# Start-up of the first layer: `first_pair`, its weight loading and splitting, and the order of its opening work

A Trainium2 kernel in Tile, reviewed for correctness before it was run.

## The reference

~~~python
import jax
import jax.numpy as jnp
from jax import lax
import numpy as np
D_MODEL = 1024
BATCH = 1
SEQ = 512
DEPTH = 2
CTX_LEN = 256
GRID_W = 64
EPS = 1e-6
F32 = jnp.float32
ATT_HEADS = 8
ATT_KV_HEADS = 2
ATT_GROUP = ATT_HEADS // ATT_KV_HEADS
HEAD_DIM = 64
WINDOW = 128
WBLK = 128
ROPE_BASE = 10000.0
ROPE_AXIS_DIM = HEAD_DIM // 2
ROPE_FREQS = ROPE_AXIS_DIM // 2
GLA_HEADS = 4
GLA_DK = 64
GLA_DV = 128
GLA_RANK = 16
GLA_TAU = 16.0
RET_HEADS = 4
RET_DK = 64
RET_DV = 128
CHUNK = 64
N_BRANCH = 3
BRANCH_W = ATT_HEADS * HEAD_DIM
D_FF = 2816
CONV_W = 3
IN_SIZES = (
    ATT_HEADS * HEAD_DIM, ATT_KV_HEADS * HEAD_DIM, ATT_KV_HEADS * HEAD_DIM,
    GLA_HEADS * GLA_DK, GLA_HEADS * GLA_DK, GLA_HEADS * GLA_DV, GLA_HEADS * GLA_DV,
    2 * GLA_RANK,
    RET_HEADS * RET_DK, RET_HEADS * RET_DK, RET_HEADS * RET_DV, RET_HEADS * RET_DV,
    N_BRANCH * D_MODEL,
)
D_IN = sum(IN_SIZES)
kernel_name = 'hybrid_parallel_mixer_dit'
def heads(a, n):
    return a.reshape(*a.shape[:-1], n, a.shape[-1] // n)
def rms_norm(a, g):
    af = a.astype(F32)
    y = af * lax.rsqrt(jnp.mean(af * af, axis=-1, keepdims=True) + EPS)
    return (y * g.astype(F32)).astype(a.dtype)
def split_in(z):
    idx = [int(i) for i in np.cumsum(IN_SIZES)[:-1]]
    return jnp.split(z, idx, axis=-1)
def axial_rope_tables(n_tokens):
    rows = n_tokens // GRID_W
    row = jnp.repeat(jnp.arange(rows, dtype=F32), GRID_W)
    col = jnp.tile(jnp.arange(GRID_W, dtype=F32), rows)
    inv = ROPE_BASE ** (-jnp.arange(ROPE_FREQS, dtype=F32) * 2.0 / ROPE_AXIS_DIM)
    ang = jnp.stack([row[:, None] * inv, col[:, None] * inv], axis=1)
    return jnp.cos(ang), jnp.sin(ang)
def axial_rope(a, cos, sin):
    af = a.astype(F32).reshape(*a.shape[:-1], 2, 2, ROPE_FREQS)
    a1, a2 = af[..., 0, :], af[..., 1, :]
    c = cos[None, :, None]
    s = sin[None, :, None]
    out = jnp.stack([a1 * c - a2 * s, a2 * c + a1 * s], axis=-2)
    return out.reshape(a.shape).astype(a.dtype)
def window_attention(q, k, v, kc, vc, sink):
    B, T, H, D = q.shape
    L = kc.shape[1]
    nb = T // WBLK
    scale = D ** -0.5
    qb = q.reshape(B, nb, WBLK, ATT_KV_HEADS, ATT_GROUP, D)
    def band(a):
        ap = jnp.pad(a, ((0, 0), (WBLK, WBLK), (0, 0), (0, 0)))
        return jnp.concatenate(
            [ap[:, j * WBLK:j * WBLK + T].reshape(B, nb, WBLK, ATT_KV_HEADS, D) for j in range(3)], axis=2)
    kb, vb = band(k), band(v)
    slot = jnp.arange(3 * WBLK)
    rel = slot[None, :] - WBLK - jnp.arange(WBLK)[:, None]
    kpos = jnp.arange(nb)[:, None] * WBLK - WBLK + slot[None, :]
    mask = (jnp.abs(rel) <= WINDOW)[None] & ((kpos >= 0) & (kpos < T))[:, None, :]
    s_loc = jnp.einsum('bnihgd,bnshd->bnhgis', qb, kb).astype(F32) * scale
    s_loc = jnp.where(mask[None, :, None, None], s_loc, -jnp.inf)
    s_ctx = jnp.einsum('bnihgd,bchd->bnhgic', qb, kc).astype(F32) * scale
    s_sink = jnp.broadcast_to(sink.astype(F32).reshape(1, 1, ATT_KV_HEADS, ATT_GROUP, 1, 1),
                              s_loc.shape[:-1] + (1,))
    p = jax.nn.softmax(jnp.concatenate([s_loc, s_ctx, s_sink], axis=-1), axis=-1).astype(v.dtype)
    o = (jnp.einsum('bnhgis,bnshd->bnihgd', p[..., :3 * WBLK], vb)
         + jnp.einsum('bnhgic,bchd->bnihgd', p[..., 3 * WBLK:3 * WBLK + L], vc))
    return o.reshape(B, T, H * D)
def context_attention(qc, kc, vc, sink):
    B, L, H, D = qc.shape
    qg = qc.reshape(B, L, ATT_KV_HEADS, ATT_GROUP, D)
    s = jnp.einsum('bihgd,bjhd->bhgij', qg, kc).astype(F32) * D ** -0.5
    s_sink = jnp.broadcast_to(sink.astype(F32).reshape(1, ATT_KV_HEADS, ATT_GROUP, 1, 1), s.shape[:-1] + (1,))
    p = jax.nn.softmax(jnp.concatenate([s, s_sink], axis=-1), axis=-1).astype(vc.dtype)
    o = jnp.einsum('bhgij,bjhd->bihgd', p[..., :L], vc)
    return o.reshape(B, L, H * D)
def chunk_scan(q, k, v, g, s0):
    B, T, H, K = q.shape
    V = v.shape[-1]
    n = T // CHUNK
    q, k, v, g = (a.astype(F32).reshape(B, n, CHUNK, H, a.shape[-1]) for a in (q, k, v, g))
    b = jnp.cumsum(g, axis=2)
    b_last = b[:, :, -1]
    q_in = q * jnp.exp(b)
    k_in = k * jnp.exp(-b)
    lower = jnp.tril(jnp.ones((CHUNK, CHUNK), dtype=bool))
    att = jnp.where(lower, jnp.einsum('bnihk,bnjhk->bnhij', q_in, k_in), 0.0)
    o_intra = jnp.einsum('bnhij,bnjhv->bnihv', att, v)
    k_end = k * jnp.exp(b_last[:, :, None] - b)
    ds = jnp.einsum('bnjhk,bnjhv->bnhkv', k_end, v)
    def step(S, inp):
        dec, d = inp
        return S * jnp.exp(dec)[..., None] + d, S
    s_fin, s_start = lax.scan(step, s0.astype(F32), (jnp.moveaxis(b_last, 1, 0), jnp.moveaxis(ds, 1, 0)))
    s_start = jnp.moveaxis(s_start, 0, 1)
    o = o_intra + jnp.einsum('bnihk,bnhkv->bnihv', q_in, s_start)
    return o.reshape(B, T, H, V), s_fin
def bidir_scan(lat, ctx_in):
    q, k, v, gf, gb = lat
    qc, kc, vc, gcf, gcb = ctx_in
    B, _, H, K = q.shape
    zero = jnp.zeros((B, H, K, v.shape[-1]), F32)
    oc_f, sc_f = chunk_scan(qc, kc, vc, gcf, zero)
    oc_b, sc_b = chunk_scan(*(jnp.flip(a, 1) for a in (qc, kc, vc, gcb)), zero)
    o_f, _ = chunk_scan(q, k, v, gf, sc_f)
    o_b, _ = chunk_scan(*(jnp.flip(a, 1) for a in (q, k, v, gb)), sc_b)
    return o_f + jnp.flip(o_b, 1), oc_f + jnp.flip(oc_b, 1)
def conv_ffn(h, w_up, conv_w, conv_b, w_down):
    u = h @ w_up
    u = lax.conv_general_dilated(u, conv_w[:, None, :], window_strides=(1,), padding=((1, 1),),
                                 dimension_numbers=('NWC', 'WIO', 'NWC'),
                                 feature_group_count=u.shape[-1]) + conv_b
    a, bv = jnp.split(u, 2, axis=-1)
    return (jax.nn.silu(a) * bv) @ w_down
def token_mixers(h, hc, w_in, q_norm_g, k_norm_g, sink, gla_gate_w, gla_gate_b, gla_norm_g,
                 ret_log_decay, ret_norm_g, w_branch, w_out, cos, sin, with_ctx):
    (aq, ak, av, gq, gk, gv, gr, ga, rq, rk, rv, rg, mg) = split_in(h @ w_in)
    (caq, cak, cav, cgq, cgk, cgv, cgr, cga, crq, crk, crv, crg, cmg) = split_in(hc @ w_in)
    qa = axial_rope(rms_norm(heads(aq, ATT_HEADS), q_norm_g), cos, sin)
    ka = axial_rope(rms_norm(heads(ak, ATT_KV_HEADS), k_norm_g), cos, sin)
    kca = rms_norm(heads(cak, ATT_KV_HEADS), k_norm_g)
    vca = heads(cav, ATT_KV_HEADS)
    o_a = window_attention(qa, ka, heads(av, ATT_KV_HEADS), kca, vca, sink)
    def gla_inputs(q, k, v, a):
        lr = heads(a, 2)
        log_a = jax.nn.log_sigmoid(
            (jnp.einsum('btzr,zrk->btzk', lr, gla_gate_w) + gla_gate_b).astype(F32)) / GLA_TAU
        return (heads(q, GLA_HEADS) * GLA_DK ** -0.5, heads(k, GLA_HEADS), heads(v, GLA_HEADS),
                heads(log_a[:, :, 0], GLA_HEADS), heads(log_a[:, :, 1], GLA_HEADS))
    o_g, oc_g = bidir_scan(gla_inputs(gq, gk, gv, ga), gla_inputs(cgq, cgk, cgv, cga))
    log_gamma = -jnp.exp(ret_log_decay.astype(F32))
    def ret_inputs(q, k, v, rotate):
        q = heads(q, RET_HEADS)
        k = heads(k, RET_HEADS) * RET_DK ** -0.5
        if rotate:
            q, k = axial_rope(q, cos, sin), axial_rope(k, cos, sin)
        return (q, k, heads(v, RET_HEADS),
                jnp.broadcast_to(log_gamma[0][:, None], q.shape),
                jnp.broadcast_to(log_gamma[1][:, None], q.shape))
    o_r, oc_r = bidir_scan(ret_inputs(rq, rk, rv, True), ret_inputs(crq, crk, crv, False))
    def gated_out(o, g, norm_g, n):
        y = rms_norm(o, norm_g) * jax.nn.silu(heads(g, n)).astype(F32)
        return y.reshape(g.shape).astype(g.dtype)
    def merge(oa, og, orr, m):
        ys = jnp.einsum('btzw,zwd->btzd', jnp.stack([oa, og, orr], axis=2), w_branch)
        return jnp.sum(jax.nn.sigmoid(heads(m, N_BRANCH)) * ys, axis=2) @ w_out
    y = merge(o_a, gated_out(o_g, gr, gla_norm_g, GLA_HEADS), gated_out(o_r, rg, ret_norm_g, RET_HEADS), mg)
    if not with_ctx:
        return y, None
    qca = rms_norm(heads(caq, ATT_HEADS), q_norm_g)
    yc = merge(context_attention(qca, kca, vca, sink),
               gated_out(oc_g, cgr, gla_norm_g, GLA_HEADS),
               gated_out(oc_r, crg, ret_norm_g, RET_HEADS), cmg)
    return y, yc
def setup_inputs(seed: int = 0) -> dict:
    key = jax.random.key(seed)
    ks = jax.random.split(key, 24)
    D = D_MODEL
    def nrm(k, shape, scale):
        return jax.random.normal(k, shape, F32) * scale
    ret_base = jnp.log(-jnp.log(1.0 - 2.0 ** (-5.0 - jnp.arange(RET_HEADS, dtype=F32))))
    return {
        'x': nrm(ks[0], (BATCH, SEQ, D), 1.0),
        'c': nrm(ks[1], (BATCH, D), 1.0),
        'ctx': nrm(ks[2], (BATCH, CTX_LEN, D), 1.0),
        'c_ctx': nrm(ks[3], (D,), 1.0),
        'ada_w': nrm(ks[4], (DEPTH, D, 6 * D), 0.5 * D ** -0.5),
        'ada_b': nrm(ks[5], (DEPTH, 6 * D), 0.02),
        'norm1_g': 1.0 + nrm(ks[6], (DEPTH, D), 0.05),
        'norm2_g': 1.0 + nrm(ks[7], (DEPTH, D), 0.05),
        'w_in': nrm(ks[8], (DEPTH, D, D_IN), D ** -0.5),
        'attn_q_norm_g': 1.0 + nrm(ks[9], (DEPTH, HEAD_DIM), 0.05),
        'attn_k_norm_g': 1.0 + nrm(ks[10], (DEPTH, HEAD_DIM), 0.05),
        'attn_sink': nrm(ks[11], (DEPTH, ATT_HEADS), 0.5),
        'gla_gate_w': nrm(ks[12], (DEPTH, 2, GLA_RANK, GLA_HEADS * GLA_DK), GLA_RANK ** -0.5),
        'gla_gate_b': nrm(ks[13], (DEPTH, 2, GLA_HEADS * GLA_DK), 0.1),
        'gla_out_norm_g': 1.0 + nrm(ks[14], (DEPTH, GLA_DV), 0.05),
        'ret_log_decay': ret_base[None, None, :] + nrm(ks[15], (DEPTH, 2, RET_HEADS), 0.1),
        'ret_out_norm_g': 1.0 + nrm(ks[16], (DEPTH, RET_DV), 0.05),
        'w_branch': nrm(ks[17], (DEPTH, N_BRANCH, BRANCH_W, D), BRANCH_W ** -0.5),
        'w_out': nrm(ks[18], (DEPTH, D, D), D ** -0.5),
        'ffn_up': nrm(ks[19], (DEPTH, D, 2 * D_FF), D ** -0.5),
        'ffn_conv_w': nrm(ks[20], (DEPTH, CONV_W, 2 * D_FF), CONV_W ** -0.5),
        'ffn_conv_b': nrm(ks[21], (DEPTH, 2 * D_FF), 0.02),
        'ffn_down': nrm(ks[22], (DEPTH, D_FF, D), D_FF ** -0.5),
    }
def reference(x, c, ctx, c_ctx, ada_w, ada_b, norm1_g, norm2_g, w_in, attn_q_norm_g, attn_k_norm_g,
              attn_sink, gla_gate_w, gla_gate_b, gla_out_norm_g, ret_log_decay, ret_out_norm_g,
              w_branch, w_out, ffn_up, ffn_conv_w, ffn_conv_b, ffn_down):
    cos, sin = axial_rope_tables(x.shape[1])
    for l in range(DEPTH):
        with_ctx = l < DEPTH - 1
        mod = (jax.nn.silu(c) @ ada_w[l] + ada_b[l])[:, None, :]
        mod_c = jax.nn.silu(c_ctx) @ ada_w[l] + ada_b[l]
        sh1, sc1, gt1, sh2, sc2, gt2 = jnp.split(mod, 6, axis=-1)
        csh1, csc1, cgt1, csh2, csc2, cgt2 = jnp.split(mod_c, 6, axis=-1)
        h = rms_norm(x, norm1_g[l]) * (1.0 + sc1) + sh1
        hc = rms_norm(ctx, norm1_g[l]) * (1.0 + csc1) + csh1
        y, yc = token_mixers(h, hc, w_in[l], attn_q_norm_g[l], attn_k_norm_g[l], attn_sink[l],
                             gla_gate_w[l], gla_gate_b[l], gla_out_norm_g[l], ret_log_decay[l],
                             ret_out_norm_g[l], w_branch[l], w_out[l], cos, sin, with_ctx)
        x = x + gt1 * y
        h2 = rms_norm(x, norm2_g[l]) * (1.0 + sc2) + sh2
        x = x + gt2 * conv_ffn(h2, ffn_up[l], ffn_conv_w[l], ffn_conv_b[l], ffn_down[l])
        if with_ctx:
            ctx = ctx + cgt1 * yc
            hc2 = rms_norm(ctx, norm2_g[l]) * (1.0 + csc2) + csh2
            ctx = ctx + cgt2 * conv_ffn(hc2, ffn_up[l], ffn_conv_w[l], ffn_conv_b[l], ffn_down[l])
    return x
_drawn_inputs = setup_inputs
def setup_inputs(seed=0):
    import zlib
    import numpy as np
    out = dict(_drawn_inputs(seed))
    spreads = {}
    factors = {'attn_q_norm_g': 8.0,
     'attn_k_norm_g': 8.0,
     'attn_sink': 8.0,
     'gla_gate_b': 7.836,
     'gla_out_norm_g': 7.313,
     'ret_out_norm_g': 7.05,
     'ffn_conv_b': 6.754,
     'norm2_g': 2.982}
    for name, (base, spread) in spreads.items():
        noise = np.random.default_rng([zlib.crc32(name.encode()), seed]).standard_normal(out[name].shape)
        drawn = base * np.exp(spread * noise) if base else spread * noise
        out[name] = jnp.asarray(drawn.astype(out[name].dtype))
    for name, factor in factors.items():
        out[name] = (out[name] * factor).astype(out[name].dtype)
    return out
~~~

## The kernel before

This version passed the check below.

Parts that the change does not touch are left out, as marked.

~~~python
from contextlib import ExitStack
from collections import deque
import numpy as np
import concourse.bass as bass
import concourse.tile as tile
from concourse import mybir
F32 = mybir.dt.float32
F32R = mybir.dt.float32r
AF = mybir.ActivationFunctionType
ALU = mybir.AluOpType
AX = mybir.AxisListType
PSUM = bass.MemoryType.PSUM
DRAM = bass.MemoryType.DRAM
L, D, KD = 2, 1024, 8
TL, TC = 512, 256
TA = TL + TC
DFF = 2816
NFF = DFF // 128
EPS = 1e-6
BIG = 3.0e38
NEG = -1.0e30
GROUPS = [(0, 8), (8, 15), (15, 22)]
CON = {}
# ... lines 24 to 29 left out
NCON = _n
SML = {}
# ... lines 32 to 37 left out
NSML = _n
# ... lines 39 to 73 left out
def pack(a):
    A = {k: np.asarray(v) for k, v in a.items()}
# ... lines 76 to 78 left out
    def units(w):
        K, N = w.shape
        return w.reshape(K // 128, 128, N // 128, 128).transpose(2, 1, 0, 3)
    def wide(w):
        K, N = w.shape
# ... lines 84 to 95 left out
    s["qg"] = np.tile(A["attn_q_norm_g"].T, (2, 1))
    s["kg"] = np.tile(A["attn_k_norm_g"].T, (2, 1))
# ... lines 98 to 133 left out
SHAPES = {
# ... lines 135 to 141 left out
U_AQ, U_AK, U_AV, U_GQ, U_GK, U_GR = 0, 4, 5, 6, 8, 10
U_RQ, U_RK, U_RG, U_MG = 14, 16, 18, 22
SWAP = [(i + 16) % 32 for i in range(32)]
FNEXT = {4: 5, 5: 0, 0: 1, 1: 2, 2: 3}
BNEXT = {5: 4, 4: 3, 3: 2, 2: 1, 1: 0}
FORDER = [4, 5, 0, 1, 2, 3]
BORDER = [5, 4, 3, 2, 1, 0]
def staged(items, stages):
    for r in range(len(items) + len(stages) - 1):
        for n, f in enumerate(stages):
            if 0 <= r - n < len(items):
                f(items[r - n])
                yield
RATE = [(1.198, 2.0, 0.693, 0.817), (1.26, 1.65, 0.655, 1.08)]
LAG = [{'add': 2.4, 'parts': 0.4, 'low': 1.8, 'newton': 1.6, 'rs': 4.2, 'keys': 10.4, 'hi2': 5.0, 'lo2': 1.5}, {'add': 3.6, 'parts': 0.2, 'low': 0.8, 'newton': 1.6, 'rs': 2.2, 'keys': 6.8, 'hi2': 4.2, 'lo2': 2.3}]
FRONT = {256: 1.0, 512: 0.7}
# ... lines 158 to 167 left out
class Wide(Job):
    def __init__(self, src, h, t0, evac, share=None):
        Job.__init__(self, src, h, [(0, TA)], evac, m=256, share=share)
        self.t0, self.wide, self.kp = t0, True, 2
def cost(cols):
    return 3 * sum((b - a) / 512.0 * 0.216 for a, b in cols)
class Norm:
# ... lines 175 to 180 left out
    def square(self, k, wait):
# ... lines 182 to 184 left out
        self.n += 1
        sq = p.tP("sq")
        nc.scalar.activation(out=sq[:, 0:w], in_=self.x(k)[:, a:b], func=AF.Square)
        if self.n == 1:
            self.acc = sq
            return
        if self.n < 8:
            nc.vector.tensor_tensor(out=self.acc[:, 0:w], in0=self.acc[:, 0:w], in1=sq[:, 0:w], op=ALU.add)
            return
        def f():
            ps = p.pm()
            nt = w // 128
            for t in range(nt):
                for v in (self.acc, sq):
                    nc.tensor.matmul(ps[:, 2 * t:2 * t + 2], v[:, 128 * t:128 * t + 128], p.c("ones"),
                                     start=(v is self.acc), stop=(v is sq))
            self.rs = p.smp.tile([128, 6], F32, name="rs", tag="nsm")
            nc.scalar.activation(out=self.rs[:, 0:nt], in_=ps[:, 0:2 * nt].rearrange("p (t u) -> p t u", u=2)[:, :, 0],
# ... lines 203 to 212 left out
    def steps(self):
# ... lines 214 to 218 left out
        for t in range((self.b - self.a) // 128):
            nc.tensor.transpose(p.nps[:, o + t * 128:o + t * 128 + 128], self.rs[:, t:t + 1].to_broadcast([128, 128]), p.c("ident"))
        nv = [int(lo >= TL) for lo, hi in self.segs]
        A = p.smp.tile([128, 8, 2], F32, name="A", tag="A")
        hs = {}
        mod = lambda t, v: p.mod[self.l][:, t, v:v + 1]
        def first(k):
            if k > 7:
                return
            h = hs[k] = self.room(k) if self.room else p.t3("h")
            for v, (lo, hi) in zip(nv, self.segs):
                nc.vector.scalar_tensor_tensor(out=h[:, lo:hi], in0=self.x(k)[:, lo:hi], scalar=A[:, k, v:v + 1],
                                               in1=pb(lo, hi), op0=ALU.mult, op1=ALU.mult)
                nc.scalar.activation(out=p.hh[:, k, lo:hi], in_=h[:, lo:hi], func=AF.Identity, bias=mod(self.sh0 + k, v))
                if k % 2:
                    nc.scalar.activation(out=h[:, lo:hi], in_=h[:, lo:hi], func=AF.Identity, bias=mod(self.sh0 + k, v))
        yield
        if self.tag:
            p.need(self.tag)
        for v in nv:
            nc.vector.scalar_tensor_tensor(out=A[:, :, v], in0=p.mod[self.l][:, self.sc0:self.sc0 + 8, v], scalar=1.0,
                                           in1=p.s(self.gname, 8 * self.l, 8 * self.l + 8), op0=ALU.add, op1=ALU.mult)
        first(0)
        for k in range(8):
            h = hs.pop(k)
            first(k + 1)
            for v, (lo, hi) in zip(nv, self.segs):
                hh = p.hh[:, k, lo:hi].bitcast(F32)
                if k % 2:
                    nc.gpsimd.tensor_tensor(out=p.hl[:, k, lo:hi], in0=h[:, lo:hi], in1=hh, op=ALU.subtract)
                    continue
                nc.vector.scalar_tensor_tensor(out=p.hl[:, k, lo:hi], in0=h[:, lo:hi], scalar=mod(self.sh0 + k, v),
                                               in1=hh, op0=ALU.add, op1=ALU.subtract)
            self.ready = k + 1
            yield
class Prog:
    def __init__(self, tc, ctx, ins, out):
        self.tc, self.nc, self.i, self.out = tc, tc.nc, ins, out
        P = lambda **k: ctx.enter_context(tc.tile_pool(**k))
# ... lines 258 to 272 left out
        self.hh = self.hp.tile([128, 8, TA], F32R, name="hh")
        self.hl = self.hp.tile([128, 8, TA], F32R, name="hl")
        self.h = lambda k, part: (self.hl if part else self.hh)[:, k, :]
    def t3(self, name, n=TA, dt=F32):
        return self.t3p.tile([128, n], dt, name=name, tag="t3")
    def tP(self, name):
        return self.t3p.tile([128, TA], F32, name=name, tag="P")
    def t2(self, name, shape=(128, 512), dt=F32):
        return self.t2p.tile(list(shape), dt, name=name, tag="t2")
    def slot(self, k, shape, dt=F32, name=None):
        return self.sp.tile(list(shape), dt, name=name or f"slot{k}", tag=f"s{k}")
    def pg(self):
        return self.pp.tile([128, 1024], F32, name="pg", tag="pg", bufs=2)
    def psS(self):
        return self.pp.tile([128, 1024], F32, name="ps", tag="ps", bufs=1)
    def pm(self):
        return self.pp.tile([128, 512], F32, name="pm", tag="pm", bufs=2)
# ... lines 290 to 308 left out
    def ahead(self):
        while self.front:
            if next(self.front[0].gen, self) is self:
                self.front.popleft()
            else:
                return True
        return False
    def step(self):
        while self.side:
            if next(self.side[0], self) is self:
                self.side.popleft()
            else:
                return True
        return False
    def tagged(self, tag, gen):
        yield from gen
        self.done.add(tag)
    def need(self, tag):
        while tag not in self.done:
            self.step()
            self.age(0.5)
        if tag == "rout":
            self.done.discard(tag)
    def drain(self):
        while self.step():
            self.age(0.5)
        self.due = 0.0
    def defer(self, us, f):
        self.later.append((us, f))
    def flush(self):
        while self.later:
            self.age(0.5)
    def load(self, job, parts=2):
        if job is None or job.share:
            return
        for k in range(job.kp * len(job.raw), min(job.nk, job.kp * parts), job.kp):
            n = min(job.kp, job.nk - k) * job.m
            raw = self.wp.tile([128, 512], F32, name="raw", tag="w")
            self.nc.sync.dma_start(out=raw[:, 0:n], in_=job.src[:, k * job.m:k * job.m + n])
            job.raw.append((raw, n))
    def split_w(self, job, part=1):
        if job is None:
            return
        if job.share:
            job.w = job.share.w
            return
        nc = self.nc
        self.load(job)
        for raw, n in job.raw[len(job.w):part + 1]:
            by_k = lambda v: v[:, 0:n].rearrange("p (k c) -> p k c", c=job.m)
            if job.home:
                k = job.kp * len(job.w)
                hi, lo = (v[:, k:k + n // job.m] for v in job.home())
            elif job.both:
                m = job.m
                both = self.wp.tile([128, 512], F32R, name="wb", tag="w")[:, 0:2 * n].rearrange("p (k c) -> p k c", c=2 * m)
                hi, lo = both[:, :, 0:m], both[:, :, m:2 * m]
            else:
                hi, lo = (by_k(self.wp.tile([128, 512], F32R, name=f"w{p}", tag="w")) for p in "hl")
            raw = by_k(raw)
            nc.scalar.activation(out=hi, in_=raw, func=AF.Copy)
            eng = nc.gpsimd if job.pool else nc.vector
            eng.tensor_tensor(out=lo, in0=raw, in1=hi.bitcast(F32), op=ALU.subtract)
            job.w.append((hi, both) if job.both else (hi, lo))
    def chunk(self, job, k, cols=None):
        nc = self.nc
        if job.ps is None:
            job.ps = self.pg()
        cols = cols or job.cols
        passes = [(0, 0), (0, 1), (1, 0)]
        if job.both:
            passes = [(0, 1), (1, 0)] if k else [(1, 0), (0, 1)]
        for n, (a, b) in enumerate(passes):
            m = job.m * (2 if job.both and a else 1)
            for lo, hi in cols:
                nc.tensor.matmul(job.ps[0:m, lo:hi], job.w[k // 4][a][:, k % 4, :], job.h(k, b)[:, lo:hi],
                                 start=(k == 0 and n == 0), stop=(k == job.nk - 1 and n == len(passes) - 1))
            self.beat(cost(cols) / 3)
    def chunk_wide(self, job, k):
        nc = self.nc
        if job.ps is None:
            job.ps = self.pg()
        for n, (a, b) in enumerate(((0, 0), (1, 0), (0, 1))):
            for t in range(3):
                o = 128 * (job.t0 + t)
                nc.tensor.matmul(job.ps[:, 256 * t:256 * t + 256], job.h(k, b)[:, o:o + 128], job.w[k // 2][a][:, k % 2, :],
                                 start=(k == 0 and n == 0 and t != 1), stop=(k == job.nk - 1 and n == 2 and t > 0))
            self.beat(cost(job.cols) / 3)
    def flow(self, jobs):
        flat = [x for j in jobs for x in (j[:2] if isinstance(j, tuple) else (j,))]
        at = {id(j): n for n, j in enumerate(flat)}
        nxt = lambda j, d: flat[at[id(j)] + d] if at[id(j)] + d < len(flat) else None
        prev = None
        for item in jobs:
            if isinstance(item, tuple):
                a, b, norms = item
                if not prev:
                    self.first_pair(a, b, nxt(b, 1), nxt(b, 2))
                    prev = b
                    continue
                if a.pre:
                    a.pre()
                self.split_w(a)
                prev.evac(prev.ps)
                self.split_w(b)
                n1, n2 = nxt(b, 1), nxt(b, 2)
                self.load(n1)
                for norm in norms:
                    last = norm is norms[-1]
                    for k in range(10):
# ... lines 419 to 427 left out
                        if last and k == 4:
                            self.split_w(n1, 0)
                        if last and k == 7:
                            a.evac(a.ps)
                            self.load(n2)
                            self.split_w(n1)
                prev = b
                continue
            job = item
            if job.pre:
                job.pre()
            self.split_w(job)
            n1, n2 = nxt(job, 1), nxt(job, 2)
            if job.wide:
                n3 = nxt(job, 3)
                for k in range(job.nk):
# ... lines 444 to 446 left out
                    if not job.share:
                        if k == 0:
                            self.split_w(job, 3)
                        if k == 2:
                            self.load(n2, 4)
                            if not n2.wide:
                                self.load(n3)
                    elif k % 2 and (n1.wide or k == 3):
                        self.split_w(n1, k // 2)
                prev = job
                continue
            segs = job.cols if job.by_seg else [job.cols]
            for k, seg in ((k, seg) for seg in segs for k in range(job.nk)):
                self.chunk(job, k, [seg] if job.by_seg else None)
                if k == 0 and seg == segs[0]:
                    if n1 and n1.wide:
                        self.load(n1, 4)
                    else:
                        self.load(n2)
                    if prev and not prev.late:
                        prev.evac(prev.ps)
                    self.split_w(n1)
                    if prev and prev.late:
                        prev.evac(prev.ps)
# ... lines 471 to 473 left out
                if k == job.nk - 2 and seg == segs[-1] and not (n1 and n1.wide or n2 and n2.wide) and (job.nk * cost(job.cols) > 4.0 or n2 and n2.early):
                    self.split_w(n2, 0)
            prev = job
        prev.evac(prev.ps)
# ... lines 478 to 482 left out
    def setup(self):
        nc, i = self.nc, self.i
        n2 = CON["tsf"][0]
        self.con = self.cp.tile([128, n2], F32, name="con")
        self.ts = self.cp.tile([128, 256], F32R, name="ts")
        self.sml = self.cp.tile([128, NSML], F32, name="sml")
# ... lines 489 to 493 left out
        self.epsD = self.cp.tile([128, 2], F32, name="eps")
        nc.vector.memset(self.epsD[:, 0:1], EPS)
        nc.vector.memset(self.epsD[:, 1:2], 64.0 * EPS)
        self.cs = self.cp.tile([128, 8, 32], F32, name="cs")
        nc.vector.memset(self.cs, 0.0)
        self.mod = [self.cp.tile([128, 48, 2], F32, name=f"mod{l}") for l in range(L)]
        self.nsink = self.cp.tile([128, 16], F32, name="nsink")
        self.lg = self.cp.tile([128, 32], F32, name="lgam")
# ... lines 502 to 509 left out
    def ada(self, k, raws):
        nc = self.nc
        ps = self.pm()
        for n in range(8):
            g = n % 4
            nc.tensor.matmul(ps[32 * g:32 * g + 32, 0:256], self.cs[:, n, :], raws[n // 2][:, n % 2, :], start=(n < 4), stop=(n >= 4))
        sb = self.tP("adsb")
        nc.scalar.activation(out=sb[:, 0:256], in_=ps[:, 0:256], func=AF.Copy)
        def end():
            for j in range(2):
                nc.tensor.matmul(ps[:, 256 + 2 * j:258 + 2 * j], sb[:, 128 * j:128 * j + 128], self.c("sel2"), start=True, stop=True)
            for j, t in enumerate((8 + k, k)):
                nc.vector.tensor_scalar(out=self.mod[0][:, t, :], in0=ps[:, 256 + 2 * j:258 + 2 * j],
                                        scalar1=self.s("adab", t), scalar2=None, op0=ALU.add)
        return end
    def ada_rows(self, l, jobs, rate):
# ... lines 526 to 528 left out
        for hf in range(2):
# ... lines 530 to 538 left out
            for n in range(len(jobs) + 2):
# ... lines 540 to 543 left out
                if n < 2:
                    continue
                t, nv = jobs[n - 2]
                raw = raws.popleft()
                for v in range(nv):
                    m = self.mod[l][:, t, v:v + 1]
                    acc = self.smp.tile([128, 1], F32, name="aacc", tag="aacc") if hf else m
                    nc.vector.scalar_tensor_tensor(out=junk, in0=raw, scalar=1.0, in1=cr[v], op0=ALU.mult, op1=ALU.mult,
                                                   accum_out=acc)
                    if hf:
                        nc.vector.scalar_tensor_tensor(out=m, in0=m, scalar=self.s("adab", 48 * l + t), in1=acc,
                                                       op0=ALU.add, op1=ALU.add)
                yield
    def rope(self, dst, src, then=None):
# ... lines 558 to 563 left out
        def f():
            nc.vector.tensor_tensor(out=dst, in0=t, in1=sw, op=ALU.add)
            if then:
                self.defer(self.lag["parts"], then)
        self.defer(self.lag["add"], f)
    def to_tokens(self, dst, ps):
        nc = self.nc
        v = self.t3("v")
        nc.scalar.activation(out=v, in_=ps[:, 0:TA], func=AF.Copy)
        def f():
            p = self.pg()
            for t in range(6):
                nc.tensor.transpose(p[:, t * 128:t * 128 + 128], v[:, t * 128:t * 128 + 128], self.c("ident"))
            nc.scalar.activation(out=dst(), in_=p[:, 0:TA].rearrange("p (t c) -> p t c", c=128), func=AF.Copy)
        self.defer(3, f)
    def win(self, l, u, cols, evac, pre=None, late=False):
        return Job(self.i["win"][l, u], self.h, cols, evac, pre=pre, late=late)
    def att_jobs(self, l, nq):
        nc = self.nc
        A = [(0, 512), (512, 768)]
        qc = A if nq > 512 else A[:1]
        hi = qc[-1][1]
        T = {}
        def alloc():
            T["QS"] = [self.slot(k, [128, 4, TA], F32R, name=f"QS{k}") for k in range(2)]
            T["KK"] = self.slot(2, [128, 2, 2, TA], F32R, name="KK")
            T["Va"] = self.cp.tile([128, 6, 128], F32, name="Va", tag="Va", bufs=1)
            T["rq"] = [self.smp.tile([128, 6, 4], F32, name="rq", tag=f"rq{n}", bufs=1) for n in range(2)]
            T["nrq"] = [self.smp.tile([128, 6, 4], F32, name="nrq", tag=f"nrq{n}", bufs=1) for n in range(2)]
            self.oa = self.dp.tile([128, 4, TA], F32, name=f"oa{l}")
            self.att = T
        def ev_k(ps):
            alloc()
            sq = self.t3("sq")
            nc.scalar.activation(out=sq, in_=ps[:, 0:TA], func=AF.Square)
            raw = self.t3("kraw")
            nc.scalar.activation(out=raw, in_=ps[:, 0:TA], func=AF.Copy, scale=self.s("kg", l))
            rk = self.smp.tile([128, 6, 2], F32, name="rk", tag="rk", bufs=1)
            self.defer(self.lag["rs"], lambda: self.head_rs(rk, sq, TA, 1, 1.0))
            self.defer(self.lag["keys"], lambda: self.keys(T, rk, raw))
        def ev_q(n):
            def f(ps):
                sq = self.t3("sq")
                nc.scalar.activation(out=sq[:, 0:hi], in_=ps[:, 0:hi], func=AF.Square)
                raw = self.t3("qraw")
# ... lines 609 to 663 left out
    def head_rs(self, out, sq, ncol, b, scale, then=None):
# ... lines 665 to 669 left out
        x, u = (self.smp.tile([128, 6, 2], F32, name=f"rs{n}", tag=f"rs{n}", bufs=1)[:, 0:nt] for n in "xu")
# ... lines 671 to 682 left out
    def att_mix(self, l, nq, sg):
        nc = self.nc
        T = self.att
# ... lines 686 to 688 left out
        for t in range(nq // 128):
# ... lines 690 to 694 left out
            W = nb * 128 + 256
            blocks = list(range(k0, k1)) + [4, 5]
            ts = slice(t * 128, t * 128 + 128)
            st = self.smp.tile([128, 5, 4], F32, name="st", tag="st")
# ... lines 699 to 703 left out
            for n, hd in enumerate(heads):
# ... lines 705 to 711 left out
                S, P = ps[:, c0:768], pr[n][:, 0:W]
# ... lines 713 to 743 left out
    def att_out(self, l, t, ts, sg, heads, st, pr, W, blocks):
# ... lines 745 to 755 left out
        PT = []
# ... lines 757 to 771 left out
        o = self.smp.tile([128, 256], F32, name="osb", tag="osb", bufs=1)
# ... lines 773 to 785 left out
    def gla_jobs(self, l, nq):
        nc = self.nc
        A = [(0, 512), (512, 768)]
        qc = A if nq > 512 else A[:1]
        nqc = qc[-1][1]
        T = {}
        def pre():
# ... lines 793 to 795 left out
            T["ga"] = self.cp.tile([98, TA], F32R, name="ga", tag="ga", bufs=1)
# ... lines 797 to 803 left out
            gw = T["gw"] = self.cp.tile([98, 512], F32R, name="gw", tag="gd", bufs=1)
# ... lines 805 to 827 left out
    def gla_mix(self, l, nq):
        nc = self.nc
        G = self.gla
        gqk, gv, ga, gw = G["qk"], G["v"], G["ga"], G["gw"]
        lg = self.slot(5, [128, 6, 512], name="lg")
        S = self.slot(2, [128, 6, 4, 128], name="Sg")
        E = self.smp.tile([128, 6, 4, 2], F32, name="E", tag="E", bufs=1)
        og = self.dp.tile([6, 128, 512], F32, name=f"og{l}")
        ssq = self.smp.tile([128, 6, 4], F32, name="gss", tag="oss", bufs=1)
# ... lines 837 to 841 left out
        def logits(t):
# ... lines 843 to 849 left out
            hi, lo = parts[t] = [self.t3p.tile([128, TA], F32R, name="lgp", tag="P")[:, 0:512] for _ in range(2)]
# ... lines 851 to 954 left out
    def ret_jobs(self, l, nq):
        nc = self.nc
        A = [(0, 512), (512, 768)]
        qc = A if nq > 512 else A[:1]
        T = {}
# ... lines 960 to 980 left out
    def ret_tables(self, l):
# ... lines 982 to 985 left out
        Dt = self.cp.tile([128, 4, 128], F32, name="Dt", tag="gd", bufs=1)
        qt = self.cp.tile([128, 2, 2, 128], F32, name="qt", tag="qt")
        kt = self.cp.tile([128, 4, 2], F32, name="kt", tag="kt")
        sd = self.cp.tile([128, 4], F32, name="sd", tag="sd")
# ... lines 990 to 1005 left out
    def ret_mix(self, l, nq):
# ... lines 1007 to 1009 left out
        S = self.slot(3, [128, 6, 4, 128], name="Sr")
        qsT, atT = (self.slot(k, [128, 6, 512], name=f"r{k}") for k in (4, 5))
        orr = self.dp.tile([6, 128, 512], F32, name=f"or{l}")
        ssq = self.smp.tile([128, 6, 4], F32, name="rss", tag="rss", bufs=1)
# ... lines 1014 to 1016 left out
        st = {}
        def ends(t):
            pk = self.pm()
            for pa in range(2):
# ... lines 1021 to 1069 left out
    def finish(self, out, nq, slots):
# ... lines 1071 to 1076 left out
        rs = self.smp.tile([128, 6, 4], F32, name="ors", tag="ors", bufs=1)
# ... lines 1078 to 1124 left out
    def residual(self, X, d, xin, ps, gate, segs):
        nc = self.nc
        for lo, hi in segs:
            nc.vector.scalar_tensor_tensor(out=X(d)[:, lo:hi], in0=ps[:, lo:hi], scalar=gate(d, int(lo >= TL)), in1=xin[:, lo:hi],
                                           op0=ALU.mult, op1=ALU.add)
    def layer_jobs(self, l):
        nc = self.nc
        A = [(0, 512), (512, 768)]
# ... lines 1133 to 1135 left out
        big = not last
        mod = self.mod[l]
        jobs = []
        def beside(gen, rate):
# ... lines 1140 to 1146 left out
        J = self.att_jobs(l, nq)
# ... lines 1148 to 1155 left out
        J = self.gla_jobs(l, nq)
        for j in J:
            j.pool = True
        J[1].pre = lambda: setattr(self, "rate", RATE[l][1])
        jobs += J
        J = self.ret_jobs(l, nq)
        J[1].pre = lambda: self.side.append(paced(self.gla_mix(l, nq), RATE[l][2]))
        jobs += J
        J = self.gate_jobs(l, U_GR, "gng", cols, lambda: (beside(None, 0.0), self.ret_tables(l)))
# ... lines 1165 to 1167 left out
        def merge0():
# ... lines 1169 to 1171 left out
            ol = self.slot(0, [128, 4, TA], F32R, name="ol")
            o["a"] = lambda k, part: (oh if part == 0 else ol)[:, k, :]
            def attn():
                for k in range(4):
# ... lines 1176 to 1181 left out
        J = self.branch_jobs(l, 0, lambda k, part: o["a"](k, part), cols, pre=merge0)
# ... lines 1183 to 1185 left out
        J = self.branch_jobs(l, 1, lambda k, part: o["g"](k, part), cols)
# ... lines 1187 to 1193 left out
        J = self.branch_jobs(l, 2, lambda k, part: self.y(k, part), cols, pre=lambda: self.need("rout"))
# ... lines 1195 to 1203 left out
        norm2 = [Norm(self, self.X, "n2g", l, 24, 32, [seg], tag="sc2" if l == 0 else None) for seg in segs]
        order = [(d, segs) for d in range(4)] + [(d, [s0]) for d in (4, 5, 6, 7)] + [(d, [s1]) for d in (6, 7, 4, 5)]
        def out_pre():
            for k in range(4, 7):
# ... lines 1208 to 1210 left out
            g1 = o["g1"] = self.smp.tile([128, 8, 2], F32, name="g1", tag="g1")
            nv = len(cols)
            nc.vector.tensor_scalar(out=g1[:, :, 0:nv], in0=mod[:, 16:24, 0:nv], scalar1=0.5, scalar2=None, op0=ALU.mult)
            self.Xs = [self.slot(k, [128, 4, TA], name=f"X{k}") for k in (1, 3)]
            for nm in norm2:
# ... lines 1216 to 1224 left out
        def xin(n):
            if n < len(order):
                d, sg = order[n]
                t = o["xin"][n] = self.t3("xin")
                lo, hi = sg[0][0], sg[-1][1]
                nc.sync.dma_start(out=t[:, lo:hi], in_=self.xd[:, d, lo:hi])
        def ev_o(n):
            d, sg = order[n]
            def f(ps):
                self.residual(self.X, d, o["xin"].pop(n), ps, lambda d, v: o["g1"][:, d, v:v + 1], sg)
# ... lines 1235 to 1239 left out
        def away(k):
# ... lines 1241 to 1246 left out
            return f
        jobs += self.ordered(order, ev_o, lambda d: self.i["wo"][l, d], self.h, 8, {4: away(0), 5: away(2)})
        jobs[-len(order)].pre = out_pre
        def ev_up(t, half, k):
            def f(ps):
                u = t + NFF * half
                acc = self.t3("acc")
                cw = lambda j: self.s("cw", 132 * l + 3 * u + j)
                if t == 0 and half == 0:
                    raw = self.t3("u")
                    nc.scalar.activation(out=raw[:, 0:nq], in_=ps[:, 0:nq], func=AF.Copy)
                    ps = raw
                nc.scalar.activation(out=acc[:, 0:nq], in_=ps[:, 0:nq], func=AF.Identity, scale=cw(1),
                                     bias=self.s("cb", 44 * l + u))
                for lo, hi in cols:
                    nc.vector.scalar_tensor_tensor(out=acc[:, lo + 1:hi], in0=ps[:, lo:hi - 1], scalar=cw(0),
                                                   in1=acc[:, lo + 1:hi], op0=ALU.mult, op1=ALU.add)
                    nc.vector.scalar_tensor_tensor(out=acc[:, lo:hi - 1], in0=ps[:, lo + 1:hi], scalar=cw(2),
                                                   in1=acc[:, lo:hi - 1], op0=ALU.mult, op1=ALU.add)
                if half == 0:
                    o["act"] = acc
                    def gate():
                        if "gate" in o:
                            o.pop("gate")
                            nc.scalar.activation(out=acc[:, 0:nq], in_=acc[:, 0:nq], func=AF.Silu)
                    o["gate"] = gate
                    self.defer(2.0, gate)
# ... lines 1274 to 1279 left out
                def g():
                    nc.vector.tensor_tensor(out=a[:, 0:nq], in0=a[:, 0:nq], in1=acc[:, 0:nq], op=ALU.mult)
                    self.defer(1.0, lambda ah=o["ah"], al=o["al"]: self.split(a[:, 0:nq], ah[k // 4][:, k % 4, 0:nq], al[k // 4][:, k % 4, 0:nq]))
                g()
            return f
        def ev_dn(d, g, sg):
            def f(ps):
                if l == 0:
                    self.need("gt2")
                self.residual(self.X, d, self.X(d), ps, lambda d, v: mod[:, 40 + d, v:v + 1], sg)
                if g < len(GROUPS) - 1:
                    return
# ... lines 1292 to 1305 left out
        def ffn_pre():
            if l == 0:
                self.side.append(self.tagged("gt2", self.ada_rows(0, [(t, 2) for t in range(40, 48)], 0.2)))
                self.side.append(self.ada_rows(1, [(t, 2 if t < 16 else 1) for t in range(48)], 0.12))
                self.rate = 0.12
        act = lambda k, part: o["al" if part else "ah"][k // 4][:, k % 4, :]
        for g, (t0, t1) in enumerate(GROUPS):
            J = []
            for t in range(t0, t1):
                for half in range(2):
                    J.append(Job(self.i["up"][l, t + NFF * half], self.h, cols, ev_up(t, half, t - t0), late=(t, half) != (t1 - 1, 1)))
                    J[-1].by_seg = True
            if g == 0:
                J[0].pre = ffn_pre
                J[0].early = J[1].early = J[0].pool = J[1].pool = True
                jobs.append((J[0], J[1], norm2))
                jobs += J[2:]
# ... lines 1323 to 1328 left out
            if g == len(GROUPS) - 1 and not last:
                homes = {d: lambda t=t: (t[:, :, 512:640], t[:, :, 640:768]) for d, t in ((4, self.hh), (5, self.hl))}
                jobs += self.ordered(order, lambda n, g=g: ev_dn(order[n][0], g, order[n][1]), src, act, ng, homes)
            else:
                jobs += [Job(src(d), act, cols, ev_dn(d, g, cols), nk=ng) for d in range(8)]
                for j in jobs[-7:]:
                    j.by_seg = True
                jobs[-7].pre = lambda: setattr(self, "rate", 0.5)
        return jobs
    def ordered(self, order, evac, src, h, nk, homes):
        jobs, by = [], {}
        for n, (d, segs) in enumerate(order):
            cols = [(0, 512)] if segs == [(0, 256), (256, 512)] else segs
            jobs.append(Job(src(d), h, cols, evac(n), nk=nk, share=by.get(d)))
            by.setdefault(d, jobs[-1])
            jobs[-1].home = homes.get(d)
        for n, (f, d) in enumerate(((Prog.load, 4), (Prog.load, 4), (Prog.split_w, 2), (Prog.split_w, 2))):
            jobs[n - 4].eager = [(f, d)]
        return jobs
    def X(self, k):
        return self.Xs[k // 4][:, k % 4, :]
    def run(self):
        nc = self.nc
        x0 = self.xd = self.i["x0"].rearrange("p (k t) -> p k t", k=8)
        self.xd1 = self.dp.tile([128, 8, TA], F32, name="xd1")
        self.Xs = [self.slot(k, [128, 4, TA], name=f"X{k}") for k in (1, 3)]
        for k in range(8):
            nc.sync.dma_start(out=self.X(k), in_=x0[:, k, :])
        self.setup()
        A = [(0, 512), (512, 768)]
        self.norm1 = [None, [Norm(self, self.X, "n1g", 1, 0, 8, [seg]) for seg in ((0, 512), (512, 768))]]
        jobs = []
        for l in range(L):
            jobs += self.layer_jobs(l)
        self.flow(jobs)
    def first_pair(self, a, b, n1, n2):
        nc = self.nc
        A = [(0, 512), (512, 768)]
        raws = []
        for k in (0, 2, 4, 5):
            big = self.slot(k, [128, 3, 4, 256], name="aw")
            raws += [big[:, j] for j in range(3)]
        raws = [[r[:, 0:2], r[:, 2:4]] for r in raws]
        for n in range(3):
            raws.append([self.t2("aw", (128, 2, 256)) for _ in range(2)])
        raws.append([self.cp.tile([128, 2, 256], F32, name="aw", tag=tag, bufs=1) for tag in ("gd", "qt")])
        for n, rs in enumerate(raws):
            src = self.i["ada"][n].rearrange("p (k c) -> p k c", c=256)
            for j, r in enumerate(rs):
                nc.sync.dma_start(out=r, in_=src[:, 2 * j:2 * j + 2, :])
            if n in (1, 3):
                self.load((a, b)[n // 2])
        self.con_rest()
        a.pre()
        a.pool = b.pool = True
        for k in range(8):
            sq = self.tP("sq")
            nc.scalar.activation(out=sq, in_=self.X(k), func=AF.Square)
            if k == 0:
                acc = sq
                continue
            for lo, hi in A:
                nc.vector.tensor_tensor(out=acc[:, lo:hi], in0=acc[:, lo:hi], in1=sq[:, lo:hi], op=ALU.add)
        self.silu_c()
        nc.scalar.preload_act_table_set("sqrt_and_others")
        ps = self.pm()
        for t in range(6):
            nc.tensor.matmul(ps[:, 2 * t:2 * t + 2], acc[:, 128 * t:128 * t + 128], self.c("ones"), start=True, stop=True)
        rs = self.smp.tile([128, 6], F32, name="rs", tag="nsm")
        nc.scalar.activation(out=rs, in_=ps[:, 0:12].rearrange("p (t u) -> p t u", u=2)[:, :, 0],
                             func=AF.Sqrt, scale=1.0 / D, bias=self.epsD[:, 0:1])
        nc.vector.reciprocal(out=rs, in_=rs)
        sums = lambda k: self.ada(k, raws[2 * k] + raws[2 * k + 1])
        ends = {0: sums(0)}
        nps = self.psS()
        for t in range(6):
            nc.tensor.transpose(nps[:, 128 * t:128 * t + 128], rs[:, t:t + 1].to_broadcast([128, 128]), self.c("ident"))
        SC = self.smp.tile([128, 8, 2], F32, name="A", tag="A")
        mod = self.mod[0]
        hs = {}
        def scaled(k):
            ends.pop(k)()
            h = hs[k] = self.t3("h")
            for v, (lo, hi) in enumerate(A):
                nc.vector.scalar_tensor_tensor(out=SC[:, k:k + 1, v], in0=mod[:, 8 + k:9 + k, v], scalar=1.0,
                                               in1=self.s("n1g", k, k + 1), op0=ALU.add, op1=ALU.mult)
            for v, (lo, hi) in enumerate(A):
                nc.vector.scalar_tensor_tensor(out=h[:, lo:hi], in0=self.X(k)[:, lo:hi], scalar=SC[:, k, v:v + 1],
                                               in1=nps[:, lo:hi], op0=ALU.mult, op1=ALU.mult)
        def parts(k):
            h = hs.pop(k)
            for v, (lo, hi) in enumerate(A):
                hh, hl, shift = self.hh[:, k, lo:hi], self.hl[:, k, lo:hi], mod[:, k, v:v + 1]
                nc.scalar.activation(out=hh, in_=h[:, lo:hi], func=AF.Identity, bias=shift)
                nc.vector.scalar_tensor_tensor(out=hl, in0=h[:, lo:hi], scalar=shift, in1=hh.bitcast(F32),
                                               op0=ALU.add, op1=ALU.subtract)
        scaled(0)
        self.split_w(a)
        parts(0)
        ends[1] = sums(1)
        self.split_w(b)
        order = "C0 E1 A1 B0 P2 E2 C1 P3 A2 B1 E3 A3 C2 P4 B2 E4 A4 C3 P5 B3 E5 A5 C4 P6 B4 E6 A6 C5 P7 B5 E7 A7 C6 B6 C7 B7"
        for op in order.split():
            f, k = op[0], int(op[1])
            if f == "A":
                parts(k)
            if f == "C":
                self.chunk(a, k)
            if f == "B":
                self.chunk(b, k)
            if f == "E":
                scaled(k)
            if f == "P":
                ends[k] = sums(k)
            if op == "C3":
                nc.scalar.preload_act_table_set("natural_log_exp_and_others")
                self.decays()
            if op == "C6":
                self.load(n1)
                self.split_w(n1, 0)
            if op == "C7":
                a.evac(a.ps)
                self.load(n2)
                self.split_w(n1)
def build(nc):
    ins = {k: nc.dram_tensor(k, s, F32, kind="ExternalInput").ap() for k, s in SHAPES.items()}
    out = nc.dram_tensor("out", (8, 128, TL), F32, kind="ExternalOutput").ap()
    with tile.TileContext(nc) as tc, ExitStack() as ctx:
        prog = Prog(tc, ctx, ins, out)
        with tc.manual_schedule():
            prog.run()
def kernel(**inputs):
    import concourse.bacc as bacc
    from concourse.bass_utils import run_bass_kernel_spmd
    nc = bacc.Bacc("TRN2", target_bir_lowering=False, num_devices=1)
    build(nc)
    r = run_bass_kernel_spmd(nc, [pack(inputs)], core_ids=[0])
    o = r.results[0]["out"].reshape(D, TL)
    return np.ascontiguousarray(o.T).reshape(1, TL, D)
~~~

## The change

The change shortens the opening of the kernel, where the first norm, the first modulation sums and the first two projections overlap. It fetches the first weight block of both jobs early and splits each second block only after the chunk streams have begun. It keeps the tensor engine busy with throwaway matmuls on `X` while the norm is being prepared, and cuts the last square so that the sum of squares finishes sooner. It also folds the two scale computations per k into one `tensor_scalar` and moves the second modulation sum behind the first chunk.

~~~diff
--- before.py
+++ after.py
@@ -352,9 +352,10 @@
         if job.share:
             job.w = job.share.w
             return
         nc = self.nc
-        self.load(job)
+        if part:
+            self.load(job)
         for raw, n in job.raw[len(job.w):part + 1]:
             by_k = lambda v: v[:, 0:n].rearrange("p (k c) -> p k c", c=job.m)
             if job.home:
                 k = job.kp * len(job.w)
@@ -1375,21 +1376,28 @@
         for n, rs in enumerate(raws):
             src = self.i["ada"][n].rearrange("p (k c) -> p k c", c=256)
             for j, r in enumerate(rs):
                 nc.sync.dma_start(out=r, in_=src[:, 2 * j:2 * j + 2, :])
-            if n in (1, 3):
-                self.load((a, b)[n // 2])
+            if n in (1, 5):
+                for job in (a, b):
+                    self.load(job, 1 + n // 5)
         self.con_rest()
         a.pre()
         a.pool = b.pool = True
+        none = self.pg()
+        B = [(0, 384), (384, 768)]
+        def idle(k):
+            for lo, hi in B:
+                nc.tensor.matmul(none[:, 0:256], self.X(k)[:, lo:lo + 128], self.X(k)[:, lo + 128:hi], start=True, stop=True)
         for k in range(8):
+            idle(k)
             sq = self.tP("sq")
-            nc.scalar.activation(out=sq, in_=self.X(k), func=AF.Square)
             if k == 0:
                 acc = sq
-                continue
-            for lo, hi in A:
-                nc.vector.tensor_tensor(out=acc[:, lo:hi], in0=acc[:, lo:hi], in1=sq[:, lo:hi], op=ALU.add)
+            for lo, hi in B if k == 7 else [(0, TA)]:
+                nc.scalar.activation(out=sq[:, lo:hi], in_=self.X(k)[:, lo:hi], func=AF.Square)
+                if k:
+                    nc.vector.tensor_tensor(out=acc[:, lo:hi], in0=acc[:, lo:hi], in1=sq[:, lo:hi], op=ALU.add)
         self.silu_c()
         nc.scalar.preload_act_table_set("sqrt_and_others")
         ps = self.pm()
         for t in range(6):
@@ -1408,11 +1416,9 @@
         hs = {}
         def scaled(k):
             ends.pop(k)()
             h = hs[k] = self.t3("h")
-            for v, (lo, hi) in enumerate(A):
-                nc.vector.scalar_tensor_tensor(out=SC[:, k:k + 1, v], in0=mod[:, 8 + k:9 + k, v], scalar=1.0,
-                                               in1=self.s("n1g", k, k + 1), op0=ALU.add, op1=ALU.mult)
+            nc.vector.tensor_scalar(out=SC[:, k], in0=mod[:, 8 + k], scalar1=1.0, scalar2=self.s("n1g", k), op0=ALU.add, op1=ALU.mult)
             for v, (lo, hi) in enumerate(A):
                 nc.vector.scalar_tensor_tensor(out=h[:, lo:hi], in0=self.X(k)[:, lo:hi], scalar=SC[:, k, v:v + 1],
                                                in1=nps[:, lo:hi], op0=ALU.mult, op1=ALU.mult)
         def parts(k):
@@ -1421,14 +1427,15 @@
                 hh, hl, shift = self.hh[:, k, lo:hi], self.hl[:, k, lo:hi], mod[:, k, v:v + 1]
                 nc.scalar.activation(out=hh, in_=h[:, lo:hi], func=AF.Identity, bias=shift)
                 nc.vector.scalar_tensor_tensor(out=hl, in0=h[:, lo:hi], scalar=shift, in1=hh.bitcast(F32),
                                                op0=ALU.add, op1=ALU.subtract)
+        self.split_w(a, 0)
         scaled(0)
-        self.split_w(a)
+        idle(0)
+        idle(1)
         parts(0)
-        ends[1] = sums(1)
-        self.split_w(b)
-        order = "C0 E1 A1 B0 P2 E2 C1 P3 A2 B1 E3 A3 C2 P4 B2 E4 A4 C3 P5 B3 E5 A5 C4 P6 B4 E6 A6 C5 P7 B5 E7 A7 C6 B6 C7 B7"
+        self.split_w(b, 0)
+        order = "C0 P1 B0 E1 A1 P2 C1 E2 P3 A2 B1 E3 A3 C2 P4 B2 E4 A4 C3 P5 B3 E5 A5 C4 P6 B4 E6 A6 C5 P7 B5 E7 A7 C6 B6 C7 B7"
         for op in order.split():
             f, k = op[0], int(op[1])
             if f == "A":
                 parts(k)
@@ -1439,8 +1446,10 @@
             if f == "E":
                 scaled(k)
             if f == "P":
                 ends[k] = sums(k)
+            if op in ("C1", "B1"):
+                self.split_w(a if f == "C" else b)
             if op == "C3":
                 nc.scalar.preload_act_table_set("natural_log_exp_and_others")
                 self.decays()
             if op == "C6":
~~~

## The check

The check is the build for the chip, then a run in the instruction-level simulator with its race detector on. The run must end, and the outputs must be finite and agree with the reference within bounds. The ways it can end:

A. it passes
B. a data race: two accesses to the same memory (SBUF, PSUM or DRAM) that nothing orders, a PSUM bank conflict among them
C. a semaphore race: a wait that different increments can meet, or an increment or clear that is not ordered with a wait and can change what the wait sees
D. deadlock or hang: instructions wait on each other for ever, whether the build finds the cycle, the simulator stops, or the run times out
E. NaN or inf turns up in an output or on the way
F. wrong values: finite, but they differ from the reference by more than the check allows
G. a read of memory that was never written or still holds another tile's data, or an access out of bounds
H. the build refuses the kernel: no space, an operand or instruction that the hardware rules do not allow, or a check of the builder such as low-precision accumulation
I. the chip stops the program with an error

## The review, before the run

**PSUM slots.** `none = self.pg()` adds a third tile to tag `pg`, which has `bufs=2`. Its first write is `idle(0)` in the square loop, and its last is `idle(1)` after `scaled(0)`. `a.ps` is first written at C0 and `b.ps` at B0, both later in PE order. `none` and `a.ps` take the two slots, and `b.ps` takes the slot that `none` gives back, so no slot waits on later work. No other engine touches `none`, and its writes are ordered on PE. The next job's `pg` follows `a.evac(a.ps)`. The first chunk of `a` or `b` uses `start=True` in each bank, so bits left by `idle` cannot leak into a sum.

**Operands of `idle`.** With B = (0,384),(384,768), the stationary operand is 128 columns and the moving one 256. The output `none[:, 0:256]` is half a bank. Both operands are F32, as in the existing `ones` and `ada` matmuls. `X(k)` is written by the DMAs in `run` and is not reused until the evacuations at C7 and later. A write-only tile has a precedent in `junk` in `ada_rows`.

**Weight blocks.** The loads run at n=1 with parts 1 and at n=5 with parts `1 + 5 // 5` = 2, so each job gets two raws. `split_w(a, 0)` and `split_w(b, 0)` fill `w[0]` before C0 and B0. The full splits follow C1 and B1, and `w[1]` is first used by C4 and B4. At the last split the needed tiles in tag `w` are four of `a`, four of `b` and one raw. That is nine, the same peak as when `split_w(b)` ended before.

**`if part: self.load(job)`.** This is the place of least trust, because it reaches beyond `first_pair`.
- In `flow`, `split_w(n2, 0)` at `job.nk - 2` runs only if `n1` is not wide. In that case `self.load(n2)` ran at k=0 of the same job.
- The tuple path calls `self.load(n1)` before its k=4 split.
- The shared wide job's k=1 split has part 0. Its target was loaded by `self.load(n2, 4)` in the unshared job before it.
- C6 loads `n1` first.

A call that found no raw would do nothing. Visible ordinary jobs, and tuple jobs after the first pair, later call `split_w` with part at least 1 before their chunks, so their blocks would still be completed. Some lines of `flow` are omitted, which leaves a small doubt.

**New order string.** P1 precedes E1, P2 precedes E2, and so on to P7 and E7. Every E(k) precedes A(k), and every A(k) precedes C(k) and B(k). For k=1 the sequence is P1 B0 E1 A1 P2 C1, with B1 later. At most one `ada` result is outstanding, so `pm` (two slots) and the `adsb` tile need no more room than before. `ends.pop(k)` always finds its key. The `h` tiles overlap no more than before.

**Scale.** `SC[:, k]` and `mod[:, 8 + k]` are both [128, 2]. `self.s("n1g", k)` is a per-partition scalar, as in `self.s("adab", t)`. (mod + 1) * g equals the former two instructions, column by column. `end()` writes both mod columns first, on the same engine, and Tile tracks that dependency.

**Squares.** The expression parses as `B if k == 7 else [(0, TA)]`. At k=0 the square initialises all of `acc`. Later passes cover columns 0 to 768 exactly once, and each element's addition order is unchanged. The `ones` matmuls follow in program order.

**Activation tables.** The splits and `parts` use Copy and Identity. The Trainium skill's ScalarE page says such cheap functions sit in every set, so moving them around the preloads changes nothing.

**PSUM sharing.** `ada` and `end()` still share one bank per `pm` tile. `end()` multiplies `sb`, which is copied from that bank, so its PE write follows the ScalarE read.

Chances: A 92%, B 1%, C 0.5%, D 2%, E 0.5%, F 1%, G 1%, H 1.5%, I 0.5%.

Forecast: A

## The result

The version passed the check. It also gave the right result on a Trainium2 chip.

## Which parts matter

Each of these was run through the same check:

- the change without its part at lines 356 to 356 (from `self.load(job)`) of the kernel before: passed the check
- the change without its part at lines 1379 to 1380 (from `if n in (1, 3):`) of the kernel before: passed the check

## Why

The check passed, so each risky place has to be held by something in the code.

**The third `pg` tile.** `none = self.pg()` shares a tag with `bufs=2` with `a.ps` and `b.ps`. In code order the writes are:
1. `idle(k)` for k = 0 to 7 in the square loop.
2. `idle(0)` and `idle(1)` after `scaled(0)`.
3. C0, the first write of `a.ps`, which takes the second slot.
4. B0, the first write of `b.ps`, which needs the slot of `none`.

All the writes of `none` stand before B0 on the same engine, and nothing reads it. An `idle` call placed after B0 would have broken this. B0 would wait for `none` to be released, while the last write of `none` stood behind B0 on the tensor engine (not run).

**What `idle` leaves in PSUM.** It writes `none[:, 0:256]`, and that bank later belongs to a chunk accumulator. `chunk` sets `start=(k == 0 and n == 0)` for each column range, so the first matmul in each bank overwrites. The PSUM page of the Trainium skill says that such a matmul clears the written-bits over the whole bank, in the 32-partition quadrants that it writes.

**Half-split weights.** `split_w(a, 0)` and `split_w(b, 0)` slice `job.raw[0:1]` and fill `w[0]`. `chunk` reads `job.w[k // 4]`, so k = 0 to 3 need only that block. The calls after C1 and B1 slice `job.raw[1:2]` and fill `w[1]`, which C4 and B4 are the first to read. Had those calls stood after C4 and B4, `job.w[1]` would not have existed (not run).

**The loads.** `1 + n // 5` is 1 at n = 1 and 2 at n = 5, so each job has both raws before the first split. The run that keeps the old load lines also passed. It too leaves two raws per job before the first split, only in another queue order.

**The guard `if part:`.** The run without it passed, so the guard is not needed for the result. In `first_pair` it changes nothing: with two raws, `range(job.kp * len(job.raw), ...)` starts at 8 and is empty. At the visible part-0 calls in `flow` and at C6, an earlier `load` has already fetched the target. An omitted caller could differ, but both versions pass.

**The order string.** The opening is now `C0 P1 B0 E1 A1 P2 C1 E2 P3`. Each P(k) precedes E(k), each E(k) precedes A(k), and each A(k) precedes C(k) and B(k). One `ends` entry at most is pending, so `pm` with `bufs=2` has room. Had E1 stood before P1, `ends.pop(1)` would have failed while the program was being built (not run).

**Scale and squares.** `tensor_scalar` computes (mod + 1) * g over both columns of `SC[:, k]`, with the same two operations in the same order as before. The square at k = 0 writes all of `acc`. At k = 7 the two ranges of `B` tile 0 to 768 exactly. Each element still receives its additions in the order k = 1 to 7.

The evidence does not settle whether the throwaway matmuls save time, because no timing is shown. Only two parts were removed singly. The idle matmuls, the order string and the scale were not tested apart.

## On a chip

This version also gave the right result on a Trainium2 chip, so a simulator pass leaves little open here about the values. The gain remains open: the Trainium skill's page on matmul and the clock gate says that the tensor engine's clock depends on recent activity, which is a reason why extra matmuls could help, but nothing shown measures it.

## The review in hindsight

The review was right. The deciding step was the PSUM paragraph: it put the last write of `none` before C0 and B0 in tensor-engine order, which removed a plausible deadlock, and it noted that `start=True` makes the leftover data harmless.

It named the guard in `split_w` as the place of least trust, walked the visible part-0 callers and kept a small doubt for the omitted lines of `flow`. The passing run, and the passing run without the guard, close that doubt as far as this check goes. The review could have added that an already loaded job makes `load` an empty loop, so the guard does nothing in `first_pair`.

The count of nine `w` tiles assumes that neither job has `both` set, which the review does not say. With `both` set there would be fewer tiles, so the conclusion stands.

## What to carry to other kernels

When a scratch tile joins a tag that is already fully used, place its last access against the first write of each later tile of that tag, in engine order. When preparation is split into parts, check which index each consumer first reads and that the part exists before that step. When an order string is edited, check every producer and consumer pair again and count how many results are pending at once. A part whose removal also passes is not needed for that check's result as long as the rest stays as it is; another part may be covering for it.
